# A change to a kernel

A Trainium2 kernel in Tile for eight cores. Each change is traced through the code before it is run; then its result is given, and at the end why.

## The inputs

From the reference program:

~~~python
D_MODEL = 2048
BATCH = 1
SEQ = 256
DEPTH = 1
PLE_DIM = 256
D_CONV = D_MODEL // 2
CONV_K = 3
D_REC = D_MODEL // 2
HG_HEAD_DIM = 128
HG_HEADS = D_REC // HG_HEAD_DIM
HG_VDIM = D_REC // HG_HEADS
CHUNK = 64
EPS = 1e-6
LB_FLOOR = 1e-30
IN_SPLITS = [D_CONV, D_CONV, D_CONV, D_CONV,
             D_REC, D_REC, D_REC, D_REC,
             D_MODEL, D_MODEL]
IN_COLS = sum(IN_SPLITS)
kernel_name = "hybrid_shortconv_hgrn2_gated_merge"
_drawn_inputs = setup_float32
def setup_float32(seed: int = 0) -> dict:
    key = jax.random.key(0)
    ks = jax.random.split(key, 16)
    f32 = jnp.float32
    nrm = lambda k, shp: jax.random.normal(k, shp, f32)
    return {
        "x": nrm(ks[0], (BATCH, SEQ, D_MODEL)),
        "p": nrm(ks[1], (DEPTH, BATCH, SEQ, PLE_DIM)),
        "norm_mix_g": 1.0 + 0.02 * nrm(ks[2], (DEPTH, D_MODEL)),
        "w_in": nrm(ks[3], (DEPTH, D_MODEL, IN_COLS)) * D_MODEL ** -0.5,
        "conv_w": nrm(ks[4], (DEPTH, CONV_K, D_CONV)) * CONV_K ** -0.5,
        "lb_param": 0.1 * nrm(ks[5], (DEPTH, D_REC)),
        "hg_norm_g": 1.0 + 0.02 * nrm(ks[6], (DEPTH, D_REC)),
        "w_a_out": nrm(ks[7], (DEPTH, D_CONV, D_MODEL)) * D_CONV ** -0.5,
        "w_b_out": nrm(ks[8], (DEPTH, D_REC, D_MODEL)) * D_REC ** -0.5,
        "w_o": nrm(ks[9], (DEPTH, D_MODEL, D_MODEL)) * D_MODEL ** -0.5,
        "ple_norm_g": 1.0 + 0.02 * nrm(ks[10], (DEPTH, D_MODEL)),
        "w_ple_gate": nrm(ks[11], (DEPTH, D_MODEL, D_MODEL)) * D_MODEL ** -0.5,
        "w_ple_proj": nrm(ks[12], (DEPTH, PLE_DIM, D_MODEL)) * PLE_DIM ** -0.5,
        "final_norm_g": 1.0 + 0.02 * nrm(ks[13], (D_MODEL,)),
    }
def setup_float32(seed=0):
    import zlib
    import numpy as np
    out = dict(_drawn_inputs(seed))
    spreads = {}
    factors = {'norm_mix_g': 4.066,
     'hg_norm_g': 64.0,
     'ple_norm_g': 64.0,
     'final_norm_g': 7.689,
     'p': 8.0,
     'w_ple_gate': 8.0,
     'w_ple_proj': 8.0}
    for name, (base, spread) in spreads.items():
        noise = np.random.default_rng([zlib.crc32(name.encode()), seed]).standard_normal(out[name].shape)
        drawn = base * np.exp(spread * noise) if base else spread * noise
        out[name] = __import__('jax').numpy.asarray(drawn.astype(out[name].dtype))
    for name, factor in factors.items():
        out[name] = (out[name] * factor).astype(out[name].dtype)
    return out
def setup_inputs():
    return {k: jnp.asarray(v).astype(jnp.bfloat16) for k, v in setup_float32(0).items()}
~~~

## The kernel

This version passes the check below.

~~~python
import ml_dtypes
import numpy as np
import concourse.bass as bass
from concourse import mybir
from concourse.kernels.custom_comms.operand import DstId, remote_transfer
from concourse.libnrt import PhysicalAddress, get_dma_mask_from_physical, logical_to_physical_core_id
FULL = ("core_a", "core_b", "hbm")
BF = mybir.dt.bfloat16
F32 = mybir.dt.float32
U8 = mybir.dt.uint8
ACTF = mybir.ActivationFunctionType
ALU = mybir.AluOpType
EPS = 1e-6
LEVELS = (0, 1, 2, 4, 8, 16, 32, 64)
def input_shard_spec():
    cols = (None, None, FULL)
    return {
        "w_a_out": cols,
        "w_b_out": cols,
        "w_o": cols,
        "w_ple_gate": cols,
        "w_ple_proj": cols,
        "conv_w": cols,
        "hg_norm_g": (None, FULL),
        "ple_norm_g": (None, FULL),
        "final_norm_g": (FULL,),
    }
def _constants():
    s = np.arange(128)[:, None]
    t = np.arange(128)[None, :]
    lev = np.full((128, 128), 255)
    for i, b in enumerate(LEVELS):
        if b == 0:
            mk = s == t
        else:
            mk = (s // (2 * b) == t // (2 * b)) & ((s // b) % 2 == 0) & ((t // b) % 2 == 1)
        lev[mk] = i
    return lev.astype(np.uint8)
def _engines(src, dst, taken, n):
    free = get_dma_mask_from_physical(src, dst) & ~taken
    mine = [e for e in range(16) if free >> e & 1][:n]
    assert len(mine) == n
    return sum(1 << e for e in mine)
def kernel(tc, ins, outs):
    nc = tc.nc
    out = outs[0]
    V, S, G, T, SP = nc.vector, nc.scalar, nc.gpsimd, nc.tensor, nc.sync
    masks_d = nc.inline_tensor(_constants(), name="hg_levels")
    ident_d = nc.inline_tensor(np.eye(128).astype(ml_dtypes.bfloat16), name="ident_bf")
    pid = SP.partition_id()
    with (
        tc.sbuf_pool(name="w", bufs=1) as wp,
        tc.sbuf_pool(name="act", bufs=1) as ap,
        tc.sbuf_pool(name="tmp", bufs=2) as tp,
        tc.psum_pool(name="ps", bufs=4) as pp,
    ):
        ya_all = ap.tile([128, 8, 256], BF, name="ya_all")
        yb_all = ap.tile([128, 8, 256], BF, name="yb_all")
        m_all = [ap.tile([128, 8, 2, 64], BF, name=f"m_all{h}") for h in range(4)]
        z_all = [ap.tile([128, 8, 2, 128], BF, name=f"z_all{h}") for h in range(2)]
        s_all = [ap.tile([128, 8, 1], F32, name=f"s_all{h}") for h in range(2)]
        cuts = (0, 144, 256)
        widths = (144, 112)
        o_all = [[ap.tile([128, 8, w // 2 + 1], F32, name=f"o_all{h}{n}") for n, w in enumerate(widths)] for h in range(2)]
        L = [ap.tile([128, 2, 256], F32 if i == 0 else BF, name=f"L{i}") for i in range(4)]
        shared = [*L, ya_all, yb_all, *m_all, *z_all, *s_all, *o_all[0], *o_all[1]]
        x0 = ins["x"][0]
        xtm = ap.tile([128, 2, 2048], BF, name="xtm")
        xv = x0.rearrange("(h p) d -> p h d", p=128)
        ident = wp.tile([128, 128], BF, name="ident")
        identf = wp.tile([128, 128], F32, name="identf")
        masks = wp.tile([128, len(LEVELS), 128], U8, name="masks")
        grow = ap.tile([16, 128], BF, name="grow")
        rows = ap.tile([32, 128], BF, name="rows")
        warm = ap.tile([128, 256], BF, name="warm")
        wact = ap.tile([128, 1], F32, name="wact")
        S.dma_start(out=grow[:], in_=ins["norm_mix_g"][0].rearrange("(a p) -> a p", p=128))
        S.dma_start(out=ident[:], in_=ident_d[:, :])
        V.memset(warm[:], 0.0)
        V.memset(rows[:], 0.0)
        S.activation(wact[:], warm[:, 0:1], ACTF.Sigmoid)
        wiv = ins["w_in"][0].rearrange("(a p) n -> p a n", p=128)
        def wtile():
            return wp.tile([128, 8, 256], BF, name="wt", tag="wt", bufs=4)
        def pair_cols(s0, s1):
            return pid * 128 + (pid % 2) * ((s1 - s0) * 1024 - 128) + s0 * 1024
        phases = [pair_cols(4, 5), pair_cols(6, 7), pair_cols(0, 2), pair_cols(1, 3), pid * 256 + 8192, pid * 256 + 10240]
        wt = []
        def load_w(i, gate=None):
            t = wtile()
            if gate is not None:
                V.tensor_copy(t[0:1, 0, 0:1], gate)
            a = 8 * (i % 2)
            SP.dma_start(out=t[:], in_=wiv[:, a:a + 8, bass.ds(phases[i // 2], 256)])
            wt.append(t)
        def load_rows(dst, src, gate=None):
            v = ins[src][0].rearrange("(a p) n -> p a n", p=128)
            if gate is not None:
                V.tensor_copy(dst[0:1, 0, 0:1], gate)
            SP.dma_start(out=dst, in_=v)
        def load_x(c):
            SP.dma_start(out=xtm[:, :, c * 512:(c + 1) * 512], in_=xv[:, :, c * 512:(c + 1) * 512])
        def load_w0(c):
            SP.dma_start(out=wt[c // 2][:, (c % 2) * 4:(c % 2) * 4 + 4, :],
                         in_=wiv[:, 4 * c:4 * c + 4, bass.ds(phases[0], 256)])
        wt += [wtile(), wtile()]
        load_x(0)
        load_w0(0)
        load_x(1)
        load_x(2)
        load_w0(1)
        load_x(3)
        load_w0(2)
        load_w0(3)
        for i in range(2, 4):
            load_w(i)
        lev = wp.tile([128, 128], U8, name="lev")
        g3row = wp.tile([1, 256], BF, name="g3row")
        SP.dma_start(out=lev[:], in_=masks_d[:, :])
        SP.dma_start(out=g3row[:], in_=ins["final_norm_g"][:].unsqueeze(0))
        SP.dma_start(out=rows[0:3, :], in_=ins["conv_w"][0])
        SP.dma_start(out=rows[3:4, :], in_=ins["hg_norm_g"][:, :])
        SP.dma_start(out=rows[4:6, :], in_=ins["ple_norm_g"][0].rearrange("(a p) -> a p", p=128))
        load_w(4)
        pt = ap.tile([128, 2, 256], BF, name="pt")
        w_pr = wp.tile([128, 2, 256], BF, name="w_pr")
        g3 = wp.tile([128, 256], BF, name="g3")
        xown = ap.tile([128, 2, 256], BF, name="xown")
        w_a = wp.tile([128, 8, 256], BF, name="w_a")
        w_b = wp.tile([128, 8, 256], BF, name="w_b")
        w_o = wp.tile([128, 16, 256], BF, name="w_o")
        w_g = wp.tile([128, 16, 256], BF, name="w_g")
        mhalf = wp.tile([128, 2], F32, name="mhalf")
        V.memset(mhalf[:], -0.5)
        ones_b = wp.tile([128, 128], BF, name="ones_b")
        V.memset(ones_b[:], 1.0)
        AT = ap.tile([128, 3, 128], BF, name="AT")
        V.memset(AT[:], 0.0)
        cu = ap.tile([128, 258], F32, name="cu")
        V.memset(cu[:, 0:2], 0.0)
        qbs = [ap.tile([128, 256], BF, name=f"qb{i}") for i in range(2)]
        kbs = [ap.tile([128, 256], BF, name=f"kb{i}") for i in range(2)]
        for t in (*qbs, *kbs):
            V.memset(t[:], 0.0)
        def psum(shape, dt=F32, tag="ps", bufs=4):
            return pp.tile(shape, dt, name=tag, tag=tag, bufs=bufs)
        with tc.collective(
            replica_groups=[list(range(8))], shared_outs=[t[:] for t in shared], sems=20
        ) as cc, tc.manual_schedule():
            sems = list(cc.sems)
            def gather(dst, src, pattern):
                sem = sems.pop(0)
                inc = cc.remote_dma_broadcast_einops(dst, src, remote_sem=sem, repeat=pattern)
                cc.wait_inc(sem, inc, acquire=[dst])
            def swap(dst, src, own_cols):
                sem = sems.pop(0)
                for arm in tc.SwitchCoreId([mybir.EngineType.Pool], n=128):
                    r = arm.logical % 8
                    taken, ts = 0, []
                    for d in range(2):
                        ph = logical_to_physical_core_id(arm.logical - r % 2 + d, 0, trn_type="TRN2")
                        pa = PhysicalAddress.from_phys(ph)
                        mask = _engines(arm.pa.phys, ph, taken, 8)
                        taken |= mask
                        ts.append(remote_transfer(dst_ids=[DstId(rid=pa.rid, pnc=pa.pnc)], dma_engine_mask=mask,
                                                  remote_sem=sem.sem, src=src[:, d, :], dst=dst[:, r % 2, :]))
                    cc.remote_dma_fused(ts)
                    if own_cols:
                        G.tensor_copy(xown[:], xtm[:, :, r * 256:(r + 1) * 256])
                cc.wait_inc(sem, 16, acquire=[dst])
            def rsqrt_mean(r, total, n):
                w = r.shape[1]
                V.tensor_scalar(r[:], total, 1.0 / n, EPS, ALU.mult, ALU.add)
                G.tensor_tensor(r[:], r[:], mhalf[:, 0:w], ALU.pow)
            def token_bcast(r, dst):
                for h in range(2):
                    T.matmul(dst[:, h * 128:(h + 1) * 128], r[:, h:h + 1].to_broadcast([128, 128]), identf[:],
                             start=True, stop=True)
            def cols(n):
                return slice(cuts[n], cuts[n + 1])
            wps = psum([128, 256], F32, tag="lv", bufs=2)
            def keep_warm(n):
                for _ in range(n):
                    T.matmul(wps[:], warm[:, 0:128], warm[:], start=True, stop=True)
            keep_warm(12)
            gp = psum([128, 16], BF, tag="tr", bufs=2)
            T.transpose(gp[:, 0:16], grow[:], ident[0:16, 0:16])
            gbf = wp.tile([128, 16], BF, name="gbf")
            V.tensor_copy(gbf[:], gp[:, 0:16])
            xT = ap.tile([128, 16, 256], BF, name="xT")
            sqp = ap.tile([128, 2, 4], F32, name="sqp")
            r1 = ap.tile([128, 2], F32, name="r1")
            rbc = ap.tile([128, 256], F32, name="rbc")
            def proj_part(ps, w, k0, k1, off):
                for k in range(k0, k1):
                    for d in range(2):
                        T.matmul(ps[d][:], w[:, k - off, d * 128:(d + 1) * 128], xT[:, k, :],
                                 start=(k == 0), stop=(k == 15))
            def x_chunk(c):
                for h in range(2):
                    junk = tp.tile([128, 512], BF, name="junk")
                    S.activation(junk[:], xtm[:, h, c * 512:(c + 1) * 512], ACTF.Square,
                                 accum_out=sqp[:, h, c:c + 1])
                tps = psum([128, 4, 256], BF, tag="tr", bufs=2)
                for kk in range(4):
                    for h in range(2):
                        T.transpose(tps[:, kk, h * 128:(h + 1) * 128],
                                    xtm[:, h, (4 * c + kk) * 128:(4 * c + kk + 1) * 128], ident[:])
                V.tensor_tensor(xT[:, 4 * c:4 * c + 4, :], tps[:],
                                gbf[:, 4 * c:4 * c + 4].unsqueeze(2).to_broadcast([128, 4, 256]), ALU.mult)
            ps = [psum([128, 256]) for _ in range(2)]
            G.tensor_copy(identf[:], ident[:])
            x_chunk(0)
            keep_warm(4)
            x_chunk(1)
            x_chunk(2)
            proj_part(ps, wt[0], 0, 4, 0)
            proj_part(ps, wt[0], 4, 8, 0)
            x_chunk(3)
            V.tensor_reduce(r1[:], sqp[:], mybir.AxisListType.X, ALU.add)
            rsqrt_mean(r1, r1[:], 2048)
            proj_part(ps, wt[1], 8, 12, 8)
            proj_part(ps, wt[1], 12, 16, 8)
            rps = psum([128, 256], F32, tag="tr", bufs=2)
            token_bcast(r1, rps)
            S.copy(rbc[:], rps[:])
            def f32t(name):
                return ap.tile([128, 256], F32, name=name)
            def scaled(ps, dst):
                V.tensor_tensor(dst, ps[:], rbc[:], ALU.mult)
            def pair_out(ps, i):
                u = tp.tile([128, 2, 256], L[i].dtype, name=f"u{i}")
                for d in range(2):
                    scaled(ps[d], u[:, d, :])
                swap(L[i][:], u, i == 0)
                return u
            u0 = pair_out(ps, 0)
            for i in range(len(LEVELS)):
                G.tensor_scalar(masks[:, i, :], lev[:], float(i), None, ALU.is_equal)
            load_w(5, gate=u0[0:1, 1, 0:1])
            SP.dma_start(out=pt[:], in_=ins["p"][0, 0].rearrange("(h p) d -> p h d", p=128))
            load_rows(w_pr[:], "w_ple_proj")
            load_w(6)
            load_w(7)
            load_rows(w_a[:], "w_a_out")
            load_w(8)
            load_rows(w_b[:], "w_b_out")
            load_w(9)
            load_w(10)
            Q, K, f, sq = f32t("Q"), f32t("K"), f32t("f"), f32t("sq")
            def level_mm(b):
                i = LEVELS.index(b) if b < 128 else len(LEVELS)
                qb, kb = qbs[i % 2], kbs[i % 2]
                if b == 0:
                    S.copy(qb[:], Q[:])
                    S.copy(kb[:], K[:])
                else:
                    def half(t, w):
                        return t[:].rearrange("p (n two b) -> p n two b", two=2, b=b)[:, :, w, :]
                    S.copy(half(qb, 1), half(Q, 1))
                    S.copy(half(kb, 0), half(K, 0))
                lp = psum([128, 2, 128], F32, tag="lv", bufs=2)
                yield
                if b < 128:
                    for tl in range(2):
                        sl = slice(tl * 128, tl * 128 + 128)
                        T.matmul(lp[:, tl, :], kb[:, sl], qb[:, sl], start=True, stop=True)
                    mk = masks[:, i, :].unsqueeze(1).to_broadcast([128, 2, 128])
                    V.copy_predicated(AT[:, 0:3:2, :], mk, lp[:])
                else:
                    T.matmul(lp[:, 0, :], kb[:, 0:128], qb[:, 128:256], start=True, stop=True)
                    V.tensor_copy(AT[:, 1, :], lp[:, 0, :])
            def hgrn():
                S.activation(f[:], L[0][:, 1, :], ACTF.Sigmoid)
                S.activation(sq[:], L[0][:, 0, :], ACTF.Sigmoid)
                S.activation(K[:], L[0][:, 1, :], ACTF.Sigmoid, scale=-1.0)
                V.tensor_tensor(Q[:], L[0][:, 0, :], sq[:], ALU.mult)
                V.tensor_scalar(f[:], f[:], 1e-30, None, ALU.add)
                pend = level_mm(0)
                next(pend)
                V.tensor_tensor(Q[:], Q[:], f[:], ALU.mult)
                Tb = f
                b = 1
                while True:
                    nxt = level_mm(b)
                    next(nxt)
                    if b < 128:
                        n = 128 // b
                        q4 = Q[:].rearrange("p (n two b) -> p n two b", two=2, b=b)
                        k4 = K[:].rearrange("p (n two b) -> p n two b", two=2, b=b)
                        tv = Tb[:].rearrange("p (n two) -> p n two", two=2)
                        V.tensor_tensor(q4[:, :, 1, :], q4[:, :, 1, :],
                                        tv[:, :, 0].unsqueeze(2).to_broadcast([128, n, b]), ALU.mult)
                        V.tensor_tensor(k4[:, :, 0, :], k4[:, :, 0, :],
                                        tv[:, :, 1].unsqueeze(2).to_broadcast([128, n, b]), ALU.mult)
                        if b < 64:
                            T2 = ap.tile([128, n], F32, name=f"T{2 * b}")
                            V.tensor_tensor(T2[:], tv[:, :, 0], tv[:, :, 1], ALU.mult)
                            Tb = T2
                    yield
                    for _ in pend:
                        pass
                    pend = nxt
                    if b == 128:
                        break
                    b *= 2
                yield
                for _ in pend:
                    pass
            hg = hgrn()
            def step(n=1):
                for _ in range(n):
                    next(hg, None)
            def phase(ph, between):
                ps = [psum([128, 256]) for _ in range(2)]
                for c in range(4):
                    proj_part(ps, wt[2 * ph + c // 2], 4 * c, 4 * c + 4, (c // 2) * 8)
                    for fn in between.get(c, ()):
                        fn()
                return ps
            gcol = wp.tile([128, 6], F32, name="gcol")
            def own_gains():
                rp = psum([128, 32], BF, tag="tr", bufs=2)
                T.transpose(rp[:, 0:32], rows[:], ident[0:32, 0:32])
                V.tensor_copy(gcol[:], rp[:, 0:6])
            vv = ap.tile([128, 2, 128], BF, name="vv")
            sog = f32t("sog")
            def value_gate():
                S.activation(sog[:], L[1][:, 1, :], ACTF.Sigmoid)
            def value_transpose():
                vps = psum([128, 2, 128], BF, tag="tr", bufs=2)
                for h in range(2):
                    T.transpose(vps[:, h, :], L[1][:, 0, h * 128:(h + 1) * 128], ident[:])
                V.tensor_copy(vv[:], vps[:])
                V.scalar_tensor_tensor(sog[:], sog[:], gcol[:, 3:4], L[1][:, 1, :], ALU.mult, ALU.mult)
            cv = f32t("cv")
            sza = f32t("sza")
            ya = ap.tile([128, 256], BF, name="ya")
            def conv():
                V.tensor_tensor(cu[:, 2:258], L[2][:, 0, :], L[2][:, 1, :], ALU.mult)
                V.tensor_scalar(cv[:], cu[:, 2:258], gcol[:, 2:3], None, ALU.mult)
                V.scalar_tensor_tensor(cv[:], cu[:, 1:257], gcol[:, 1:2], cv[:], ALU.mult, ALU.add)
                V.scalar_tensor_tensor(cv[:], cu[:, 0:256], gcol[:, 0:1], cv[:], ALU.mult, ALU.add)
            def conv_out():
                S.activation(sza[:], L[3][:, 1, :], ACTF.Sigmoid)
                V.tensor_tensor(cv[:], cv[:], L[3][:, 0, :], ALU.mult)
                V.tensor_tensor(sza[:], sza[:], L[3][:, 1, :], ALU.mult)
                V.tensor_tensor(ya[:], cv[:], sza[:], ALU.mult)
                gather(ya_all[:], ya[:], "R p t -> S p R t")
            hst = {}
            def head_out():
                ops = psum([128, 256], F32, tag="lv", bufs=2)
                T.matmul(ops[:], vv[:, 0, :], AT[:, 0:2, :].rearrange("p a t -> p (a t)"), start=True, stop=False)
                T.matmul(ops[:, 128:256], vv[:, 1, :], AT[:, 2, :], start=False, stop=True)
                osq = ap.tile([128, 256], BF, name="osq")
                S.activation(osq[:], ops[:], ACTF.Square)
                hst.update(ops=ops, osq=osq)
            def head_stats():
                sps = psum([128, 2], F32, tag="tr", bufs=2)
                for h in range(2):
                    T.matmul(sps[:, h:h + 1], hst["osq"][:, h * 128:(h + 1) * 128], ones_b[:, 0:1],
                             start=True, stop=True)
                ro = ap.tile([128, 2], F32, name="ro")
                rsqrt_mean(ro, sps[:], 128)
                hst["ro"] = ro
            yb = ap.tile([128, 256], BF, name="yb")
            def head_norm():
                bps = psum([128, 256], F32, tag="tr", bufs=2)
                token_bcast(hst["ro"], bps)
                rst = f32t("rst")
                V.tensor_tensor(rst[:], bps[:], sog[:], ALU.mult)
                V.tensor_tensor(yb[:], hst["ops"][:], rst[:], ALU.mult)
                gather(yb_all[:], yb[:], "R p t -> S p R t")
            def load_wo(a, gate=None):
                v = ins["w_o"][0].rearrange("(a p) n -> p a n", p=128)
                if gate is not None:
                    V.tensor_copy(w_o[0:1, 8 * a, 0:1], gate)
                SP.dma_start(out=w_o[:, 8 * a:8 * a + 8, :], in_=v[:, 8 * a:8 * a + 8, :])
            xTo = ap.tile([128, 2, 256], F32, name="xTo")
            xTg = ap.tile([128, 2, 256], F32, name="xTg")
            def own_columns():
                xps = psum([128, 2, 256], BF, tag="tr", bufs=2)
                for c in range(2):
                    for h in range(2):
                        T.transpose(xps[:, c, h * 128:(h + 1) * 128], xown[:, h, c * 128:(c + 1) * 128], ident[:])
                S.copy(xTo[:], xps[:])
                for c in range(2):
                    S.activation(xTg[:, c, :], xTo[:, c, :], ACTF.Copy, scale=gcol[:, 4 + c:5 + c])
            def load_wg(q, gate):
                v = ins["w_ple_gate"][0].rearrange("(a p) n -> p a n", p=128)
                V.tensor_copy(w_g[0:1, 4 * q, 0:1], gate)
                SP.dma_start(out=w_g[:, 4 * q:4 * q + 4, :], in_=v[:, 4 * q:4 * q + 4, :])
            pair_out(phase(1, {}), 1)
            ps = phase(2, {0: (own_gains,), 1: (step,), 2: (step,), 3: (step,)})
            pair_out(ps, 2)
            ps = phase(3, {0: (step,), 1: (step,), 2: (step, value_gate), 3: (step, value_transpose)})
            u3 = pair_out(ps, 3)
            load_w(11, gate=u3[0:1, 1, 0:1])
            load_wo(0)
            sg = ap.tile([128, 2, 2, 256], F32, name="sg")
            psa = phase(4, {0: (step,), 1: (step,), 2: (step, conv), 3: (head_out,)})
            pT = ap.tile([128, 2, 256], BF, name="pT")
            def p_transpose():
                pps = psum([128, 2, 256], BF, tag="tr", bufs=2)
                for c in range(2):
                    for h in range(2):
                        T.transpose(pps[:, c, h * 128:(h + 1) * 128], pt[:, h, c * 128:(c + 1) * 128], ident[:])
                S.copy(pT[:], pps[:])
            def g3_bcast():
                gps = psum([128, 256], F32, tag="tr", bufs=2)
                T.matmul(gps[:], ones_b[0:1, :], g3row[:], start=True, stop=True)
                S.copy(g3[:], gps[:])
            def gate_a():
                for c in range(2):
                    scaled(psa[c], sg[:, 0, c, :])
                    S.activation(sg[:, 0, c, :], sg[:, 0, c, :], ACTF.Sigmoid)
            ps = phase(5, {0: (head_stats, conv_out, gate_a), 1: (head_norm,), 2: (own_columns, g3_bcast),
                           3: (p_transpose,)})
            load_wo(1, yb[0:1, 0:1])
            for q in range(3):
                load_wg(q, yb[0:1, 0:1])
            for c in range(2):
                scaled(ps[c], sg[:, 1, c, :])
                S.activation(sg[:, 1, c, :], sg[:, 1, c, :], ACTF.Sigmoid)
            ma = ap.tile([128, 4, 2, 64], F32, name="ma")
            def merge_a(q):
                pa = psum([128, 2, 64])
                for c in range(2):
                    for k in range(8):
                        T.matmul(pa[:, c, :], w_a[:, k, c * 128:(c + 1) * 128], ya_all[:, k, q * 64:q * 64 + 64],
                                 start=(k == 0), stop=(k == 7))
                V.tensor_tensor(ma[:, q], pa[:], sg[:, 0, :, q * 64:q * 64 + 64], ALU.mult)
            def merge_b(q):
                ts = slice(q * 64, q * 64 + 64)
                pb = psum([128, 2, 64])
                for c in range(2):
                    for k in range(8):
                        T.matmul(pb[:, c, :], w_b[:, k, c * 128:(c + 1) * 128], yb_all[:, k, ts],
                                 start=(k == 0), stop=(k == 7))
                mb = tp.tile([128, 2, 64], F32, name="mb")
                V.tensor_tensor(mb[:], pb[:], sg[:, 1, :, ts], ALU.mult)
                m = tp.tile([128, 2, 64], BF, name="m", bufs=4)
                V.tensor_tensor(m[:], ma[:, q], mb[:], ALU.add)
                gather(m_all[q][:], m[:], "R p c t -> S p R c t")
                return m
            merge_a(0)
            merge_a(1)
            merge_b(0)
            merge_a(2)
            merge_b(1)
            merge_a(3)
            merge_b(2)
            m = merge_b(3)
            load_wg(3, m[0:1, 0, 0:1])
            x2T = ap.tile([128, 2, 256], F32, name="x2T")
            x2t = ap.tile([128, 2, 256], F32, name="x2t")
            pj = ap.tile([128, 2, 256], F32, name="pj")
            r2 = [ap.tile([128, 1], F32, name=f"r2{h}") for h in range(2)]
            def out_quarter(q):
                h = q // 2
                ts = slice(q * 64, q * 64 + 64)
                ps = psum([128, 2, 64])
                for c in range(2):
                    for k in range(16):
                        T.matmul(ps[:, c, :], w_o[:, k, c * 128:(c + 1) * 128], m_all[q][:, k // 2, k % 2, :],
                                 start=(k == 0), stop=(k == 15))
                z = tp.tile([128, 2, 64], BF, name="z", bufs=4)
                for c in range(2):
                    V.scalar_tensor_tensor(z[:, c, :], ps[:, c, :], gcol[:, 4 + c:5 + c], xTg[:, c, ts],
                                           ALU.mult, ALU.add)
                gather(z_all[h][:, :, :, (q % 2) * 64:(q % 2) * 64 + 64], z[:], "R p c t -> S p R c t")
                V.tensor_tensor(x2T[:, :, ts], ps[:], xTo[:, :, ts], ALU.add)
            def residual_half(h):
                xt = psum([128, 2, 128], F32, tag="tr", bufs=2)
                for c in range(2):
                    T.transpose(xt[:, c, :], x2T[:, c, h * 128:(h + 1) * 128], identf[:])
                s2 = tp.tile([128, 1], F32, name="s2")
                j2 = tp.tile([128, 256], BF, name="j2")
                S.activation(j2[:], xt[:].rearrange("p c t -> p (c t)"), ACTF.Square, accum_out=s2[:])
                gather(s_all[h][:], s2[:], "R p o -> S p R o")
                S.copy(x2t[:, h, :], xt[:].rearrange("p c t -> p (c t)"))
            def r2_half(h):
                V.tensor_reduce(r2[h][:], s_all[h][:].rearrange("p r o -> p o r"), mybir.AxisListType.X, ALU.add)
                rsqrt_mean(r2[h], r2[h][:], 2048)
            def proj_p():
                for h in range(2):
                    ps = psum([128, 256])
                    for c in range(2):
                        T.matmul(ps[:], pT[:, c, h * 128:(h + 1) * 128], w_pr[:, c, :], start=(c == 0), stop=(c == 1))
                    S.copy(pj[:, h, :], ps[:])
            proj_p()
            out_quarter(0)
            out_quarter(1)
            out_quarter(2)
            residual_half(0)
            out_quarter(3)
            r2_half(0)
            gs = [{k: tp.tile([128, n], dt, name=k) for k, n, dt in
                   (("x3", 256, F32), ("gt", 256, F32), ("s3", 2, F32), ("r3", 1, F32))}
                  for _ in range(2)]
            zs = [[ap.tile([128, w // 2 + 1], F32, name=f"zs{h}{n}") for n, w in enumerate(widths)] for h in range(2)]
            def gate_mm(h, n, ps, k0, k1):
                for k in range(k0, k1):
                    T.matmul(ps[:], z_all[h][:, k // 2, k % 2, :], w_g[:, k, cols(n)],
                             start=(k == 0), stop=(k == 15))
            def gate_sig(h, n, ps):
                S.activation(gs[h]["gt"][:, cols(n)], ps[:], ACTF.Sigmoid, scale=r2[h][:])
            def gate_mul(h, n):
                g = gs[h]
                V.tensor_tensor(g["gt"][:, cols(n)], g["gt"][:, cols(n)], pj[:, h, cols(n)], ALU.mult)
            def gate_add(h, n):
                g = gs[h]
                V.tensor_tensor(g["x3"][:, cols(n)], g["gt"][:, cols(n)], x2t[:, h, cols(n)], ALU.add)
            def gate_z(h, n):
                g = gs[h]
                V.tensor_tensor(zs[h][n][:].bitcast(BF)[:, 0:widths[n]], g["x3"][:, cols(n)], g3[:, cols(n)], ALU.mult)
            def gate_sq(h, n):
                g = gs[h]
                j3 = tp.tile([128, 256], BF, name="j3")
                S.activation(j3[:, cols(n)], g["x3"][:, cols(n)], ACTF.Square, accum_out=zs[h][n][:, widths[n] // 2:widths[n] // 2 + 1])
            def gate_send(h, n):
                gather(o_all[h][n][:], zs[h][n][:], "R p d -> S p R d")
            def final_scale(h):
                r3 = gs[h]["r3"]
                s3 = gs[h]["s3"]
                for n, w in enumerate(widths):
                    V.tensor_reduce(s3[:, n:n + 1], o_all[h][n][:, :, w // 2:w // 2 + 1].rearrange("p r o -> p o r"),
                                    mybir.AxisListType.X, ALU.add)
                V.tensor_tensor(r3[:], s3[:, 0:1], s3[:, 1:2], ALU.add)
                rsqrt_mean(r3, r3[:], 2048)
            def gate_half(h, pa, pb):
                gate_sig(h, 0, pa)
                gate_mul(h, 0)
                if h == 0:
                    r2_half(1)
                gate_add(h, 0)
                gate_z(h, 0)
                gate_sig(h, 1, pb)
                gate_sq(h, 0)
                gate_send(h, 0)
                gate_mul(h, 1)
                gate_add(h, 1)
                gate_sq(h, 1)
                gate_z(h, 1)
                gate_send(h, 1)
            def final_store(h):
                of = tp.tile([128, 8, 256], BF, name="of")
                for i, (a, b) in enumerate(((0, 2), (2, 5), (5, 8))):
                    for n, w in enumerate(widths):
                        zv = o_all[h][n][:].bitcast(BF)
                        V.tensor_scalar(of[:, a:b, cols(n)], zv[:, a:b, 0:w], gs[h]["r3"][:], None, ALU.mult)
                    (S if i == 1 else SP).dma_start(
                        out=out[0, h * 128:(h + 1) * 128, a * 256:b * 256],
                        in_=of[:, a:b, :].rearrange("p r d -> p (r d)"))
            pss = [psum([128, cuts[n + 1] - cuts[n]]) for n in (0, 1, 0, 1)]
            gate_mm(0, 0, pss[0], 0, 12)
            residual_half(1)
            gate_mm(0, 0, pss[0], 12, 16)
            gate_mm(0, 1, pss[1], 0, 16)
            gate_half(0, pss[0], pss[1])
            gate_mm(1, 0, pss[2], 0, 16)
            gate_mm(1, 1, pss[3], 0, 16)
            gate_half(1, pss[2], pss[3])
            final_scale(0)
            final_store(0)
            final_scale(1)
            final_store(1)
~~~

## The check

Each version is built for the chip and then run in the instruction-level simulator with its race detector on. The run must end, and the outputs must be finite and agree with the reference within bounds. A version can fail by a data race, a semaphore race, a deadlock, NaN or inf, wrong values, a read of memory that it has not written, or a refusal by the build. The simulator fills memory that was never written with NaN and refuses most reads of bytes that still belong to an earlier tile. Tile gives a tile its slot at its first write; tiles of one tag take their slots in the order in which the code first writes them, while other ready work may be reordered; a deadlock over slots is found when the kernel is built.

## Change 1, to the kernel above

~~~diff
--- before.py
+++ after.py
@@ -130,6 +130,8 @@
         w_b = wp.tile([128, 8, 256], BF, name="w_b")
         w_o = wp.tile([128, 16, 256], BF, name="w_o")
         w_g = wp.tile([128, 16, 256], BF, name="w_g")
+        eps_t = wp.tile([128, 1], F32, name="eps_t")
+        V.memset(eps_t[:], EPS)
         mhalf = wp.tile([128, 2], F32, name="mhalf")
         V.memset(mhalf[:], -0.5)
         ones_b = wp.tile([128, 128], BF, name="ones_b")
@@ -187,6 +189,8 @@
             T.transpose(gp[:, 0:16], grow[:], ident[0:16, 0:16])
             gbf = wp.tile([128, 16], BF, name="gbf")
             V.tensor_copy(gbf[:], gp[:, 0:16])
+            gf = wp.tile([128, 16], F32, name="gf")
+            V.tensor_copy(gf[:], gp[:, 0:16])
             xT = ap.tile([128, 16, 256], BF, name="xT")
             sqp = ap.tile([128, 2, 4], F32, name="sqp")
             r1 = ap.tile([128, 2], F32, name="r1")
@@ -206,15 +210,16 @@
                     for h in range(2):
                         T.transpose(tps[:, kk, h * 128:(h + 1) * 128],
                                     xtm[:, h, (4 * c + kk) * 128:(4 * c + kk + 1) * 128], ident[:])
-                V.tensor_tensor(xT[:, 4 * c:4 * c + 4, :], tps[:],
-                                gbf[:, 4 * c:4 * c + 4].unsqueeze(2).to_broadcast([128, 4, 256]), ALU.mult)
+                V.tensor_tensor(xT[:, 4 * c:4 * c + 3, :], tps[:, 0:3, :],
+                                gbf[:, 4 * c:4 * c + 3].unsqueeze(2).to_broadcast([128, 3, 256]), ALU.mult)
+                G.tensor_scalar(xT[:, 4 * c + 3, :], tps[:, 3, :], gf[:, 4 * c + 3:4 * c + 4], None, ALU.mult)
             ps = [psum([128, 256]) for _ in range(2)]
             G.tensor_copy(identf[:], ident[:])
             x_chunk(0)
             keep_warm(4)
             x_chunk(1)
+            proj_part(ps, wt[0], 0, 4, 0)
             x_chunk(2)
-            proj_part(ps, wt[0], 0, 4, 0)
             proj_part(ps, wt[0], 4, 8, 0)
             x_chunk(3)
             V.tensor_reduce(r1[:], sqp[:], mybir.AxisListType.X, ALU.add)
@@ -417,7 +422,7 @@
             ps = phase(5, {0: (head_stats, conv_out, gate_a), 1: (head_norm,), 2: (own_columns, g3_bcast),
                            3: (p_transpose,)})
             load_wo(1, yb[0:1, 0:1])
-            for q in range(3):
+            for q in range(2):
                 load_wg(q, yb[0:1, 0:1])
             for c in range(2):
                 scaled(ps[c], sg[:, 1, c, :])
@@ -445,7 +450,8 @@
                 return m
             merge_a(0)
             merge_a(1)
-            merge_b(0)
+            m = merge_b(0)
+            load_wg(2, m[0:1, 0, 0:1])
             merge_a(2)
             merge_b(1)
             merge_a(3)
@@ -479,8 +485,9 @@
                 S.activation(j2[:], xt[:].rearrange("p c t -> p (c t)"), ACTF.Square, accum_out=s2[:])
                 gather(s_all[h][:], s2[:], "R p o -> S p R o")
                 S.copy(x2t[:, h, :], xt[:].rearrange("p c t -> p (c t)"))
-            def r2_half(h):
+            def r2_sum(h):
                 V.tensor_reduce(r2[h][:], s_all[h][:].rearrange("p r o -> p o r"), mybir.AxisListType.X, ALU.add)
+            def r2_pow(h):
                 rsqrt_mean(r2[h], r2[h][:], 2048)
             def proj_p():
                 for h in range(2):
@@ -494,9 +501,10 @@
             out_quarter(2)
             residual_half(0)
             out_quarter(3)
-            r2_half(0)
+            r2_sum(0)
+            r2_pow(0)
             gs = [{k: tp.tile([128, n], dt, name=k) for k, n, dt in
-                   (("x3", 256, F32), ("gt", 256, F32), ("s3", 2, F32), ("r3", 1, F32))}
+                   (("x3", 256, F32), ("gt", 256, F32), ("s3", 2, F32), ("r3", 1, F32), ("a3", 1, F32))}
                   for _ in range(2)]
             zs = [[ap.tile([128, w // 2 + 1], F32, name=f"zs{h}{n}") for n, w in enumerate(widths)] for h in range(2)]
             def gate_mm(h, n, ps, k0, k1):
@@ -520,48 +528,78 @@
                 S.activation(j3[:, cols(n)], g["x3"][:, cols(n)], ACTF.Square, accum_out=zs[h][n][:, widths[n] // 2:widths[n] // 2 + 1])
             def gate_send(h, n):
                 gather(o_all[h][n][:], zs[h][n][:], "R p d -> S p R d")
-            def final_scale(h):
-                r3 = gs[h]["r3"]
-                s3 = gs[h]["s3"]
+            def piece_sum(h, n):
+                w = widths[n]
+                V.tensor_reduce(gs[h]["s3"][:, n:n + 1], o_all[h][n][:, :, w // 2:w // 2 + 1].rearrange("p r o -> p o r"),
+                                mybir.AxisListType.X, ALU.add)
+            def part_mean(h):
+                V.tensor_scalar(gs[h]["a3"][:], gs[h]["s3"][:, 0:1], 1.0 / 2048, EPS, ALU.mult, ALU.add)
+            def scale_ranks(h, of, a, b, eng):
                 for n, w in enumerate(widths):
-                    V.tensor_reduce(s3[:, n:n + 1], o_all[h][n][:, :, w // 2:w // 2 + 1].rearrange("p r o -> p o r"),
-                                    mybir.AxisListType.X, ALU.add)
-                V.tensor_tensor(r3[:], s3[:, 0:1], s3[:, 1:2], ALU.add)
-                rsqrt_mean(r3, r3[:], 2048)
-            def gate_half(h, pa, pb):
-                gate_sig(h, 0, pa)
-                gate_mul(h, 0)
-                if h == 0:
-                    r2_half(1)
-                gate_add(h, 0)
-                gate_z(h, 0)
-                gate_sig(h, 1, pb)
-                gate_sq(h, 0)
-                gate_send(h, 0)
-                gate_mul(h, 1)
-                gate_add(h, 1)
-                gate_sq(h, 1)
-                gate_z(h, 1)
-                gate_send(h, 1)
-            def final_store(h):
-                of = tp.tile([128, 8, 256], BF, name="of")
-                for i, (a, b) in enumerate(((0, 2), (2, 5), (5, 8))):
-                    for n, w in enumerate(widths):
-                        zv = o_all[h][n][:].bitcast(BF)
-                        V.tensor_scalar(of[:, a:b, cols(n)], zv[:, a:b, 0:w], gs[h]["r3"][:], None, ALU.mult)
-                    (S if i == 1 else SP).dma_start(
-                        out=out[0, h * 128:(h + 1) * 128, a * 256:b * 256],
-                        in_=of[:, a:b, :].rearrange("p r d -> p (r d)"))
+                    zv = o_all[h][n][:].bitcast(BF)[:, a:b, 0:w]
+                    if eng is V:
+                        V.tensor_scalar(of[:, a:b, cols(n)], zv, gs[h]["r3"][:], None, ALU.mult)
+                    else:
+                        S.activation(of[:, a:b, cols(n)], zv, ACTF.Copy, scale=gs[h]["r3"][:])
+            def store_ranks(h, of, a, b, eng):
+                eng.dma_start(out=out[0, h * 128:(h + 1) * 128, a * 256:b * 256],
+                              in_=of[:, a:b, :].rearrange("p r d -> p (r d)"))
             pss = [psum([128, cuts[n + 1] - cuts[n]]) for n in (0, 1, 0, 1)]
             gate_mm(0, 0, pss[0], 0, 12)
             residual_half(1)
             gate_mm(0, 0, pss[0], 12, 16)
             gate_mm(0, 1, pss[1], 0, 16)
-            gate_half(0, pss[0], pss[1])
+            gate_sig(0, 0, pss[0])
+            gate_mul(0, 0)
+            r2_sum(1)
+            gate_add(0, 0)
+            r2_pow(1)
+            gate_sig(0, 1, pss[1])
+            gate_sq(0, 0)
+            gate_mul(0, 1)
+            gate_z(0, 0)
+            gate_send(0, 0)
+            gate_add(0, 1)
+            gate_sq(0, 1)
+            gate_z(0, 1)
+            gate_send(0, 1)
             gate_mm(1, 0, pss[2], 0, 16)
             gate_mm(1, 1, pss[3], 0, 16)
-            gate_half(1, pss[2], pss[3])
-            final_scale(0)
-            final_store(0)
-            final_scale(1)
-            final_store(1)
+            gate_sig(1, 0, pss[2])
+            gate_mul(1, 0)
+            gate_add(1, 0)
+            gate_z(1, 0)
+            gate_sig(1, 1, pss[3])
+            gate_sq(1, 0)
+            gate_send(1, 0)
+            gate_mul(1, 1)
+            gate_add(1, 1)
+            gate_sq(1, 1)
+            gate_z(1, 1)
+            gate_send(1, 1)
+            S.activation(wact[:], eps_t[:], ACTF.Sqrt)
+            piece_sum(0, 0)
+            part_mean(0)
+            piece_sum(0, 1)
+            g = gs[0]
+            V.tensor_scalar(g["r3"][:], g["s3"][:, 1:2], 1.0 / 2048, g["a3"][:], ALU.mult, ALU.add)
+            G.tensor_tensor(g["r3"][:], g["r3"][:], mhalf[:, 0:1], ALU.pow)
+            of0, of1 = [tp.tile([128, 8, 256], BF, name="of") for _ in range(2)]
+            scale_ranks(0, of0, 0, 2, V)
+            store_ranks(0, of0, 0, 2, SP)
+            piece_sum(1, 0)
+            part_mean(1)
+            scale_ranks(0, of0, 2, 5, V)
+            store_ranks(0, of0, 2, 5, SP)
+            g = gs[1]
+            S.activation(g["x3"][:, 0:8], o_all[1][1][:, :, widths[1] // 2], ACTF.Copy, accum_out=g["s3"][:, 1:2])
+            S.activation(g["s3"][:, 1:2], g["s3"][:, 1:2], ACTF.Sqrt, scale=1.0 / 2048, bias=g["a3"][:])
+            scale_ranks(0, of0, 5, 8, V)
+            store_ranks(0, of0, 5, 8, SP)
+            V.reciprocal(g["r3"][:], g["s3"][:, 1:2])
+            scale_ranks(1, of1, 0, 2, V)
+            store_ranks(1, of1, 0, 2, SP)
+            scale_ranks(1, of1, 5, 8, S)
+            scale_ranks(1, of1, 2, 5, V)
+            store_ranks(1, of1, 2, 5, SP)
+            store_ranks(1, of1, 5, 8, S)
~~~

### Trace

**Step 1. The hunks in order.**
- Hunk 1: new `eps_t` in pool `w`, [128, 1] F32, filled with EPS by `V.memset`.
- Hunk 2: new `gf` [128, 16] F32, copied from PSUM tile `gp` on the vector engine.
- Hunk 3: in `x_chunk`, the vector multiply takes 3 of the 4 blocks of `tps`; the fourth goes through `G.tensor_scalar(xT[:, 4 * c + 3, :], tps[:, 3, :], gf[...])`. `tps` is PSUM tag `tr`.
- Hunk 4: `proj_part(ps, wt[0], 0, 4, 0)` moves ahead of `x_chunk(2)`.
- Hunks 5 and 6: `load_wg(2, ...)` moves behind `merge_b(0)`, gated by its `m`.
- Hunks 7 and 8: `r2_half` is split into `r2_sum` and `r2_pow`; a tile `a3` joins `gs`.
- Hunk 9: the gate half is written inline and reordered; the final scale uses partial sums, Sqrt and reciprocal for half 1; the stores are split otherwise.

**Step 2. `eps_t`.** The memset writes all 128 elements before `S.activation(wact[:], eps_t[:], ACTF.Sqrt)` reads them. Source and output are both [128, 1] in SBUF. Four more bytes of data per partition is small. This closes.

**Step 3. `gf`.** `V.tensor_copy(gf[:], gp[:, 0:16])` reads PSUM as BF and writes SBUF as F32. The transpose `T.transpose(gp[:, 0:16], grow[:], ident[0:16, 0:16])` writes all 16 columns. The vector engine may read PSUM at any dtype. As an F32 per-partition scalar, `gf[:, 3:4]` for c = 0 up to `gf[:, 15:16]` for c = 3 stays inside the tile.

**Step 4. The vector part of `x_chunk`.** For c = 0 the output is `xT[:, 0:3, :]`, the input `tps[:, 0:3, :]`, and the broadcast `[128, 3, 256]`. For c = 3 the output is `xT[:, 12:15, :]`. Shapes agree, and only one tensor input is in PSUM. The remaining block, index 3, 7, 11 or 15, is left to the other instruction, so coverage of `xT` is complete if that instruction is legal.

**Step 5. The Pool part of `x_chunk`.** Where does each operand live? `tps = psum([128, 4, 256], BF, tag="tr", bufs=2)`, and `psum` returns `pp.tile(...)` with `pp` opened as `tc.psum_pool(name="ps", bufs=4)`. So `tps[:, 3, :]` is in PSUM: bytes 1536 to 2047 of a 2048-byte bank. The instruction is `G.tensor_scalar`, and `G` is `nc.gpsimd`.

The Trainium skill's PSUM page says that GpSimd has neither a read nor a write port to PSUM, and that an instruction on it with a PSUM operand fails the back end's verifier.

Could the engine be replaced on the way? Only `nc.any` operations have their engine picked; `G` is bound explicitly, and the code sits in `tc.manual_schedule()`. No line copies `tps` to SBUF first. Every other `G` instruction in the printed code reads SBUF: `G.tensor_copy(identf[:], ident[:])`, `G.tensor_scalar(masks[:, i, :], lev[:], ...)`, `G.tensor_copy(xown[:], xtm[...])`, and the `pow` on `r` or `g["r3"]` and `mhalf`. Even `head_stats` moves `sps` through `V.tensor_scalar` into `ro` before its `pow`. The new line alone gives Pool a PSUM operand, and it is traced at the first call `x_chunk(0)`.

**Step 6. Moved `proj_part`.** It reads `xT[:, 0:4, :]` from chunk 0 and `wt[0]` columns k 0..3, loaded by `load_w0(0)`. Its group on `ps[0]` and `ps[1]` starts at k = 0 and continues at k = 4 after `x_chunk(2)`. The transposes between go to tag `tr`, in other banks, so `start` bits are undisturbed. Legal in itself.

**Step 7. `load_wg(2, m[0:1, 0, 0:1])`.** The gate writes `w_g[0:1, 8, 0:1]`, then the DMA overwrites `w_g[:, 8:12, :]`. Could the `m` ring suffer? It has `bufs=4` and four merges, so each has its own slot. The first reader of `w_g` is `gate_mm(0, 0, pss[0], 0, 12)`, later in program order. All four quarters are still loaded: 0 and 1 after phase 5, 2 and 3 from merges. This closes.

**Step 8. `r2_sum` and `r2_pow`.** For h = 0 both are called in sequence. For h = 1, `r2_sum(1)` precedes `r2_pow(1)`, with `gate_add(0, 0)` between, which touches `x3`. `gate_sig(1, 0, ...)` reads `r2[1]` after both. `residual_half(1)` has already issued the gather into `s_all[1]`. The number of gathers is unchanged, so the count of `sems` is too.

**Step 9. The gate order.** In half 0, `gate_sq(0, 0)` writes the statistic column 72 of `zs[0][0]` (144 // 2), and `gate_z(0, 0)` writes BF columns 0..143, that is F32 words 0..71. Both precede `gate_send(0, 0)`. Piece 1 has the same form with word 56. No missing writer.

**Step 10. The final scale.** Half 0: `a3 = s3[0]/2048 + EPS`, then `s3[1]/2048 + a3`, then the power -0.5; the mean is right. Half 1: `S.activation(g["x3"][:, 0:8], o_all[1][1][:, :, widths[1] // 2], ACTF.Copy, accum_out=...)` takes word 56 of 8 ranks, shape [128, 8] on both sides, and sums it. Sqrt with scale 1/2048 and bias `a3` gives the root of the mean plus EPS, and `V.reciprocal` inverts it. Overwriting `x3` follows its readers `gate_sq(1, 1)` and `gate_z(1, 1)`.

The scalar page warns that a same-engine statistic used as an operand needs a semaphore; the framework tracks such dependencies between tiles. The stores cover ranks 0..2, 2..5 and 5..8 for both halves, each after its scaling. `of0` and `of1` fill the two slots of `of`.

**Step 11. Weighing.** Only Step 5 holds a fault, and it does not depend on schedule or data: a Pool instruction takes a PSUM source. It would be met while the kernel is being built, before any simulated execution. The other places close. The forecast is a refusal by the build at `G.tensor_scalar(xT[:, 4 * c + 3, :], tps[:, 3, :], ...)`.

Verdict before the run: the build refuses it (chance of passing: 2 in 100).

### Result

The version was refused by the build.

~~~text
ValueError: I-233 (InstTensorScalarPtr): ins[0], tensor 'tr_223', is in PSUM, which the Pool engine (nc.gpsimd) cannot read or write, and the compiler refuses it. Issue this instruction on nc.vector or nc.scalar, or give it a tensor in SBUF
~~~

## Trying a fix

Step 5 found this: ins[0], 'tr_223', is x_chunk's PSUM tile tps of tag tr, read by the new G.tensor_scalar. The scalar engine can read PSUM and still keeps block 3 off the vector engine, so the repair issues the multiply there.

~~~diff
--- before.py
+++ after.py
@@ -213,5 +213,5 @@
                 V.tensor_tensor(xT[:, 4 * c:4 * c + 3, :], tps[:, 0:3, :],
                                 gbf[:, 4 * c:4 * c + 3].unsqueeze(2).to_broadcast([128, 3, 256]), ALU.mult)
-                G.tensor_scalar(xT[:, 4 * c + 3, :], tps[:, 3, :], gf[:, 4 * c + 3:4 * c + 4], None, ALU.mult)
+                S.activation(xT[:, 4 * c + 3, :], tps[:, 3, :], ACTF.Copy, scale=gf[:, 4 * c + 3:4 * c + 4])
             ps = [psum([128, 256]) for _ in range(2)]
             G.tensor_copy(identf[:], ident[:])
~~~

ACTF.Copy with an F32 [128, 1] scale gives the same product, in the form own_columns already uses for xTg, and no Pool instruction keeps a PSUM operand. Both readers of tps are tracked, so the two tr slots are safe. No tile or semaphore is added. The remaining risk is a fault in the rewritten tail that the refusal hid, such as the mixed immediate and a3 scalars; it looks small. Chance of passing: 88 in 100.

The patched version passed the check.

The run confirms that the check accepts the patched version, the rewritten tail included; it tests no hunk alone, and the patched version was not run on a chip. The patch cures the fault: the multiply of block 3 no longer gives Pool a PSUM operand, and it stays off the vector engine. It gives up Pool's share, since the scalar engine, which already squares each chunk, takes the multiply. `V.tensor_scalar` could read `tps` too, but would return that work to the vector engine.

## Why change 1 failed

The deciding rule is that Pool can neither read nor write PSUM. The message states it, and the Trainium skill's PSUM page says the same. Before the change, one `V.tensor_tensor` multiplied all four blocks, and the vector engine may read PSUM; Pool received only SBUF operands.

On a chip. The build refuses this version, so no program exists and nothing reaches a chip.

The trace in hindsight. The forecast was right, and Step 5 decided it by following `tps` to the PSUM pool and `G` to `nc.gpsimd`. Three details are false and one is loose. Step 1 gives nine hunks; the diff has eight, since the moved `proj_part` ("Hunk 4") sits in the third hunk with the `x_chunk` edit. Step 10 says "The scalar page warns" of a same-engine statistic used as an operand; that warning, ScalarE accumulator included, is on the VectorE page. Step 1 also says that the stores are split otherwise, but the rank pieces 0 to 2, 2 to 5 and 5 to 8 and the order in which the code stores them are the same as before; of the stores themselves only the issuing engines of three of the six change. Step 10 is loose in naming `gate_sq(1, 1)` and `gate_z(1, 1)` as the readers of `x3`: the overwritten columns 0 to 7 lie in piece 0, whose readers are `gate_sq(1, 0)` and `gate_z(1, 0)`, and these also come earlier. None of these touches the verdict. The refusal says nothing about Steps 6 to 10. The patched version keeps the moved projection, the later `load_wg(2, ...)` and the Sqrt and reciprocal tail, so the check accepts them together; their behaviour on a chip is not run.

To carry over. When a change moves part of an elementwise operation to `nc.gpsimd`, trace each tensor operand to its pool: a tile from a PSUM pool, such as a transpose result, is refused there, though vector and scalar instructions may read it.
